# A change to a kernel

A Trainium2 kernel in Tile. Each change is traced through the code before it is run; then its result is given, and at the end why.

## The inputs

From the reference program:

~~~python
D_MODEL = 1024
BATCH = 1
SEQ = 2048
DEPTH = 1
PLE_DIM = 256
ATT_HEADS = 8
ATT_KV_HEADS = 2
HEAD_DIM = 64
WINDOW = 128
BLOCK = 128
D_ATT = ATT_HEADS * HEAD_DIM
D_KV = ATT_KV_HEADS * HEAD_DIM
D_RNN = D_MODEL - D_ATT
RNN_BLOCKS = 8
RNN_BLOCK_DIM = D_RNN // RNN_BLOCKS
RNN_CONV = 4
LRU_C = 8.0
D_MIX = D_ATT + D_RNN
D_IN = D_ATT + 2 * D_KV + 2 * D_RNN
D_FF = 3 * D_MODEL
FFN_CONV = 3
LN_EPS = 1e-5
ALPHA = float((2 * DEPTH) ** 0.25)
BETA = float((8 * DEPTH) ** -0.25)
kernel_name = "hymba_swa_sink_rglru_convglu_deepnorm"
_first_inputs = setup_inputs
_narrow_inputs = setup_inputs
~~~

The reference program's inputs, by name, type and shape:

~~~text
x: float32 [1, 2048, 1024]
p: float32 [1, 1, 2048, 256]
w_in: float32 [1, 1024, 1792]
attn_sinks: float32 [1, 8]
rnn_conv_w: float32 [1, 4, 512]
rnn_conv_b: float32 [1, 512]
gate_a_w: float32 [1, 8, 64, 64]
gate_a_b: float32 [1, 512]
gate_x_w: float32 [1, 8, 64, 64]
gate_x_b: float32 [1, 512]
lru_lambda: float32 [1, 512]
w_out: float32 [1, 1024, 1024]
ln1_g: float32 [1, 1024]
ln1_b: float32 [1, 1024]
w_ffn_up: float32 [1, 1024, 6144]
ffn_conv_w: float32 [1, 3, 3072]
ffn_conv_b: float32 [1, 3072]
w_ffn_down: float32 [1, 3072, 1024]
ple_gate_w: float32 [1, 1024, 1024]
ple_gate_b: float32 [1, 1024]
ple_proj: float32 [1, 256, 1024]
ln2_g: float32 [1, 1024]
ln2_b: float32 [1, 1024]
~~~

## The kernel

This version passes the check below. Lines that stand in the diff are not repeated here, as marked.

~~~python
from contextlib import ExitStack
import concourse.bass as bass
import concourse.tile as tile
from concourse import mybir
from concourse.masks import make_identity
from concourse._compat import with_exitstack
F32 = mybir.dt.float32
F32R = mybir.dt.float32r
U32 = mybir.dt.uint32
AF = mybir.ActivationFunctionType
ALU = mybir.AluOpType
AX = mybir.AxisListType
P = 128
T = 512
NCH = 4
DM = 1024
NF = 24
# ... lines 18 to 26 stand in the diff
def f(ap):
    return ap.bitcast(F32)
@with_exitstack
def kernel_body(
    ctx: ExitStack,
    tc: tile.TileContext,
    xt: bass.AP,
    xn: bass.AP,
    pt: bass.AP,
    w: bass.AP,
    gw: bass.AP,
    par: bass.AP,
    rows: bass.AP,
    sinks: bass.AP,
    out: bass.AP,
):
    nc = tc.nc
# ... lines 44 to 64 stand in the diff
        return t.rearrange("p (h s) -> p h s", h=4)
    def split_ps(src, hi, lo, scale=None):
        if scale is None:
            ACT.copy(hi, src)
            DVE.tensor_tensor(lo, src, f(hi), ALU.subtract)
        else:
            ACT.activation(hi, src, AF.Copy, scale=scale)
            DVE.scalar_tensor_tensor(lo, src, scale, f(hi), ALU.mult, ALU.subtract)
    def order(i, earlier):
        for e in earlier:
            tc.add_manual_dep(
                i.ins, e.ins.name,
                mybir.DependencyInfo(mybir.DependencyClass.NoSync, mybir.DependencyReason.DATA),
                reason="issue order")
        return i
    fences = [[], []]
    def fence():
        if fences[1]:
            fences[:] = [fences[1], []]
    def act(*a, **k):
        i = order(ACT.activation(*a, **k), fences[0])
        fences[1].append(i)
# ... lines 87 to 125 stand in the diff
        lam = sm("s4", 4)
        DVE.tensor_scalar(lam, pc(C_LAM, 4), -1.0, None, ALU.mult)
        ab = sm("s4", 4)
        DVE.tensor_tensor(ab, lam, pc(C_LAM, 4), ALU.max)
        ey = sm("s4", 4)
        act(ey, ab, AF.Exp, scale=-1.0)
        fence()
        y2 = cst.tile([P, 4], F32, tag="y2", name="y2")
        DVE.tensor_scalar(y2, ey, 2.0, None, ALU.add)
        zr = cst.tile([P, 4], F32, tag="zr", name="zr")
        DVE.reciprocal(zr, y2)
        DVE.tensor_tensor(zr, zr, ey, ALU.mult)
        z2 = cst.tile([P, 4], F32, tag="z2", name="z2")
        DVE.tensor_tensor(z2, zr, zr, ALU.mult)
        ser = cst.tile([P, 4], F32, tag="ser", name="ser")
        DVE.tensor_scalar(ser, z2, 1.0 / 19.0, 1.0 / 17.0, ALU.mult, ALU.add)
        for k in (15, 13, 11, 9, 7, 5, 3, 1):
            DVE.tensor_tensor(ser, ser, z2, ALU.mult)
            DVE.tensor_scalar(ser, ser, 1.0 / k, None, ALU.add)
        DVE.tensor_tensor(ser, ser, zr, ALU.mult)
        relu = sm("s4", 4)
        DVE.tensor_scalar(relu, lam, 0.0, None, ALU.max)
        sp = cst.tile([P, 4], F32, tag="sp", name="sp")
# ... lines 149 to 166 stand in the diff
        DVE.bn_aggr(mv, st)
        rs = sm("rs", 2)
        act(rs[:, 0:1], mv[:, 1:2], AF.Sqrt, bias=epst)
# ... lines 170 to 223 stand in the diff
                s = slice((2 * j + kind) * P, (2 * j + kind + 1) * P)
                mm3(pg, gwh[:, s], gwl[:, s], xch, xcl, True, True, after)
                act(dst, pg, AF.Sigmoid, bias=pc(bc + j))
            DVE.tensor_tensor(xcs[j], xcs[j], gi, ALU.mult)
            act(rt[:, 1, :], rt[:, 0, :], AF.Tanh, scale=p4sp[:, j:j + 1])
            rts.append(rt)
        for j in range(4):
            px = bank("acc")
            done = first_stage(px, W_IN + 6 + j, xh, xl)
            if c == 0 and j == 0:
                SP.dma_start(prm, par)
# ... lines 235 to 245 stand in the diff
            xch = tm("pch", F32R)
            xcl = tm("pcl", F32R)
            ACT.copy(xch, xc)
            DVE.tensor_tensor(xcl, xc, f(xch), ALU.subtract)
            xcs.append(xc)
            xsp.append((xch, xcl))
            if c == 0 and j == 0:
                gst = wst_p.tile([P, 1024], F32, tag="wst", name=nm("wst"))
                SP.dma_start(gst, gw)
            if c == 0 and j == 1:
                split_sb(gst, gwh, gwl)
            if j > 1:
                gates(j - 2, done[2:3])
        if c > 0:
            for t in (*kk, *kl):
                DVE.tensor_copy(t[:, 0:P], f(t[:, T:T + P]))
            for t in vs:
                DVE.tensor_copy(t[:, 0, :], f(t[:, 4, :]))
        pk = bank("a")
        done = first_stage(pk, W_IN + 0, xh, xl)
        for g in range(2):
            gp, op = HALF[g], HALF[1 - g]
            split_ps(pk[gp], kk[g][gp, P:], kl[g][gp, P:])
            DVE.tensor_copy(kk[g][op, P:], f(kk[g][gp, P:]))
            DVE.tensor_copy(kl[g][op, P:], f(kl[g][gp, P:]))
        gates(2, done[2:3])
        pv = bank("a")
        done = first_stage(pv, W_IN + 1, xh, xl)
        gates(3, done[2:3])
        fence()
        for j in range(4):
            act(rts[j][:, 1, :], rts[j][:, 1, :], AF.Sqrt)
        fence()
        for j in range(4):
            act(rts[j][:, 0, :], rts[j][:, 0, :], AF.Exp, scale=m8sp[:, j:j + 1])
        for j in range(4):
            a, s, xc = rts[j][:, 0, :], rts[j][:, 1, :], xcs[j]
            DVE.scalar_tensor_tensor(s, a, 1.0, s, ALU.add, ALU.mult)
            DVE.tensor_tensor(s, s, xc, ALU.mult)
            DVE.tensor_tensor_scan(xc, a, s, htail[:, j:j + 1], ALU.mult, ALU.add)
# ... lines 286 to 292 stand in the diff
            for g in range(2):
                gp, op = HALF[g], HALF[1 - g]
                split_ps(pq[gp], qs_[g][gp, j, :], qs_[g][op, j, :], scale=0.125)
            if j == 0:
                vtp = bank("b")
                for n in range(4):
                    order(PE.transpose(vtp[:, n * P:(n + 1) * P], vt[:, n * P:(n + 1) * P], ident), done[-1:])
                vb = tm("P")
                ACT.copy(vb, vtp)
                for g in range(2):
                    split_sb(v4(vb)[:, :, 64 * g:64 * g + 64], vs[g][:, 1:5, 0:64], vs[g][:, 1:5, 64:128])
        def scores(n, g):
            first_block = c == 0 and n == 0
            qs = slice(n * P, (n + 1) * P)
            k0 = P if first_block else 0
            mx = sm("mx", 4)
            scs = []
            for hb in range(2):
                sc = bank(("sc", "acc")[g])
                scv = sc.rearrange("p (h s) -> p h s", h=2)
                group = []
                for hh in range(2):
                    j = 2 * hb + hh
                    ks = slice(n * P + k0, n * P + 256)
                    o = scv[:, hh, k0:]
                    order(PE.matmul(o, qs_[g][:, j, qs], kk[g][:, ks], start=True, stop=False), group)
                    group = [PE.matmul(o, qs_[g][:, j, qs], kl[g][:, ks], start=False, stop=True)]
                prev = neg.unsqueeze(1).broadcast_to([P, 2, P]) if first_block else scv[:, :, 0:P]
                DVE.copy_predicated(scv[:, :, P:], upper.bitcast(U32).unsqueeze(1).broadcast_to([P, 2, P]), prev)
                DVE.tensor_reduce(mx[:, 2 * hb:2 * hb + 2], scv[:, :, P:], AX.X, ALU.max)
                scs.append(scv)
            return scs, mx, group
        def softmax(g, scs, mx):
            snkg = snk[:, 4 * g:4 * g + 4]
            nmx = sm("nmx", 4)
            DVE.scalar_tensor_tensor(nmx, mx, -1.0, nsnk[:, 4 * g:4 * g + 4], ALU.mult, ALU.min)
            es = sm("es", 4)
            DVE.tensor_tensor(es, snkg, nmx, ALU.add)
            act(es, es, AF.Exp)
            sums = sm("sums", 4)
            pe = tm("P")
            pev = v4(pe)
            for j in range(4):
                act(pev[:, j, :], scs[j // 2][:, j % 2, P:], AF.Exp,
                    bias=nmx[:, j:j + 1], accum_out=sums[:, j:j + 1])
            DVE.tensor_tensor(sums, sums, es, ALU.add)
            rin = sm("rin", 4)
            DVE.reciprocal(rin, sums)
            DVE.tensor_tensor(pev, pev, rin.unsqueeze(2).broadcast_to([P, 4, P]), ALU.mult)
            ptp = bank("b")
            for j in range(4):
                PE.transpose(ptp[:, j * P:(j + 1) * P], pe[:, j * P:(j + 1) * P], ident)
            ph = tm("ph", F32R)
            pl = tm("pl", F32R)
            split_ps(ptp, ph, pl)
            return ph, pl
        def weigh(n, g, ph, pl, after):
            first_block = c == 0 and n == 0
            qs = slice(n * P, (n + 1) * P)
            gp = HALF[g]
            pch = tm("pch", F32R)
            pcl = tm("pcl", F32R)
            for src, dst in ((ph, pch), (pl, pcl)):
                POOL.affine_select(out=v4(dst), in_=v4(f(src)), compare_op=ALU.is_ge, fill=0.0,
                                   base=0, pattern=[[0, 4], [1, P]], channel_multiplier=-1)
            po = bank("b")
            vc, vp = vs[g][:, n + 1, :], vs[g][:, n, :]
            order(PE.matmul(po, vc, pch, start=True, stop=False), after)
            PE.matmul(po, vc, pcl, start=False, stop=first_block)
            if not first_block:
                for t in (ph, pl):
                    POOL.affine_select(out=v4(t), in_=v4(f(t)), compare_op=ALU.is_gt, fill=0.0,
# ... lines 365 to 371 stand in the diff
            ACT.copy(ah, v4(at)[gp])
            DVE.tensor_tensor(al, v4(at)[gp], f(ah), ALU.subtract)
        items = [(n, g) for n in range(4) for g in range(2)]
        live, last_scores = {}, []
        for i in range(len(items) + LAG):
            sc_ = scores(*items[i]) if i < len(items) else (None, None, [])
            last_scores = sc_[2] or last_scores
            if i >= LAG:
                weigh(*items[i - LAG], *live.pop(i - LAG), sc_[2])
            if i < len(items):
                live[i] = softmax(items[i][1], sc_[0], sc_[1])
        ges = []
        for j in range(4):
            pg = bank("a")
            first_stage(pg, W_IN + 10 + j, xh, xl)
            if j % 2 == 0:
                gpair = tm("ln", cols=1024)
            ge = gpair[:, (j % 2) * 512:(j % 2) * 512 + 512]
            ACT.copy(ge, pg)
            ges.append(ge)
        fence()
        for j in range(4):
            ge = ges[j]
            act(ge, ge, AF.Gelu_apprx_tanh)
            DVE.tensor_tensor(ge, ge, xcs[j], ALU.mult)
            ACT.copy(mxh[1][:, j, :], ge)
# ... lines 398 to 404 stand in the diff
        g1, b1 = load_rows(0), load_rows(1)
        for dh in range(2):
            accs = [bank(("a", "acc")[t_ // 2]) for t_ in range(NTOK)]
            ws = [wunit(W_OUT + 4 * dh + u) for u in range(4)]
# ... lines 409 to 447 stand in the diff
            ws = [wunit(W_PG + 4 * dh + u) for u in range(4)]
            for t_ in range(NTOK):
# ... lines 450 to 513 stand in the diff
            ffn_conv_w, ffn_conv_b, w_ffn_down, ple_gate_w, ple_gate_b, ple_proj,
            ln2_g, ln2_b):
    import numpy as np
    A = lambda a: np.asarray(a)
    x2, p2 = A(x)[0], A(p)[0, 0]
    xt = x2.T.reshape(8, P, NCH, T).transpose(2, 1, 0, 3)
    xn = x2.reshape(NCH, NTOK, P, DM)
    pt = p2.T.reshape(2, P, NCH, T).transpose(2, 1, 0, 3)
    heads = np.concatenate([np.r_[j * 64:(j + 1) * 64, (4 + j) * 64:(5 + j) * 64] for j in range(4)])
    cols = np.concatenate([np.arange(512, 640), np.arange(640, 768), heads, np.arange(768, 1792)])
    def mtiles(m):
        k, n = m.shape
        return m.reshape(k // P, P, n // P, P).transpose(2, 1, 0, 3).reshape(n // P, P, 1024)
    def ktiles(m):
        k, n = m.shape
        return m.reshape(k // 256, 2, P, n // 512, 512).transpose(3, 0, 2, 1, 4).reshape(-1, P, 1024)
    up = mtiles(A(w_ffn_up)[0]).reshape(2, NF, P, 1024).transpose(1, 0, 2, 3).reshape(2 * NF, P, 1024)
    rows_out = np.concatenate([heads, np.arange(512, 1024)])
    w = np.concatenate([
        mtiles(A(w_in)[0][:, cols]),
        ktiles(A(w_out)[0][rows_out]),
        up,
        ktiles(A(w_ffn_down)[0]),
        ktiles(A(ple_gate_w)[0]),
        ktiles(A(ple_proj)[0]),
    ])
    ga, gx = A(gate_a_w)[0], A(gate_x_w)[0]
    gw = np.zeros((P, 8, P), ga.dtype)
    for j in range(4):
        for kind, g in enumerate((ga, gx)):
            for b in range(2):
                gw[64 * b:64 * b + 64, 2 * j + kind, 64 * b:64 * b + 64] = g[2 * j + b]
    ch = lambda a, n: A(a).reshape(-1, n, P).transpose(2, 1, 0).reshape(P, -1)
    par = np.concatenate([
        ch(A(rnn_conv_w)[0], 4), ch(A(rnn_conv_b)[0], 4), ch(A(gate_a_b)[0], 4),
        ch(A(gate_x_b)[0], 4), ch(A(lru_lambda)[0], 4), ch(A(ffn_conv_w)[0], NF),
        ch(A(ffn_conv_b)[0], NF)], axis=1)
    rows = np.stack([A(ln1_g)[0], A(ln1_b)[0], A(ple_gate_b)[0], A(ln2_g)[0], A(ln2_b)[0]])
    got = dict(xt=xt, xn=xn, pt=pt, w=w, gw=gw.reshape(P, 1024), par=par, rows=rows,
               sinks=A(attn_sinks))
    return {k: np.ascontiguousarray(v) for k, v in got.items()}
def kernel(**inputs):
    import concourse.bacc as _bacc
    from concourse.bass_utils import run_bass_kernel_spmd as _run
    nc = _bacc.Bacc("TRN2", target_bir_lowering=False, num_devices=1)
    laid = _layout(**inputs)
    arrays, args = {}, []
    for name in _INS:
        a = laid[name]
        arrays[f"in_{name}_dram"] = a
        args.append(nc.dram_tensor(f"in_{name}_dram", a.shape, mybir.dt.from_np(a.dtype), kind="ExternalInput").ap())
    args.append(nc.dram_tensor("out_0_dram", (NCH * T, DM), F32, kind="ExternalOutput").ap())
    with tile.TileContext(nc) as tc:
        kernel_body(tc, *args)
    r = _run(nc, [arrays], core_ids=[0])
    return r.results[0]["out_0_dram"].reshape(1, NCH * T, DM)
~~~

## The check

Each version is built for the chip and then run in the instruction-level simulator with its race detector on. The run must end, and the outputs must be finite and agree with the reference within bounds. A version can fail by a data race, a semaphore race, a deadlock, NaN or inf, wrong values, a read of memory that it has not written, or a refusal by the build. The simulator fills memory that was never written with NaN and refuses most reads of bytes that still belong to an earlier tile. Tile gives a tile its slot at its first write; tiles of one tag take their slots in the order in which the code first writes them, while other ready work may be reordered; a deadlock over slots is found when the kernel is built. The race detector takes semaphore waits and drains, with what follows from them, as order. Queue order serves between TensorE's matmuls and transposes, except in the row-tile case below; on another engine it does not order a compute instruction's write after an earlier compute instruction's read, whatever the distance. It also counts as data races, when nothing orders them, two engines on one PSUM bank and 32-partition quadrant, reads included; two matmuls from different row tiles of one tiling mode into one bank and quadrant; and two Pool instructions in which different Q7 cores both read or both write the same 16 partitions, the cores being counted from each operand's start partition. A wait on an engine's compute instruction covers its earlier compute instructions. Most reads of SBUF or PSUM bytes last written under another tensor's name are refused, padding included.

## Change 1, to the kernel above

~~~diff
--- before.py
+++ after.py
@@ -18,9 +18,11 @@
 NTOK = T // P
 HALF = (slice(0, 64), slice(64, 128))
 LAG = 3
-XB = T + 32
+XB = T + 8
+N8 = 13
 ALPHA = float(2.0 ** 0.25)
 EPS = 1e-5
+HX = ("B11", "T2", "B21", "T1", "T3", "T4", "B22")
 W_IN, W_OUT, W_UP, W_DOWN, W_PG, W_PP = 0, 14, 22, 70, 94, 102
 C_CW, C_CB, C_BA, C_BX, C_LAM, C_FW, C_FB = 0, 16, 20, 24, 28, 32, 104
 NPAR = 128
@@ -44,21 +46,26 @@
     ACT, DVE, POOL, PE, SP = nc.scalar, nc.vector, nc.gpsimd, nc.tensor, nc.sync
     cst = ctx.enter_context(tc.tile_pool(name="cst", bufs=1))
     wst_p = ctx.enter_context(tc.tile_pool(name="wst", bufs=3))
-    wsp_p = ctx.enter_context(tc.tile_pool(name="wsp", bufs=4))
-    t1_p = ctx.enter_context(tc.tile_pool(name="t1", bufs=4))
-    t2_p = ctx.enter_context(tc.tile_pool(name="t2", bufs=6))
-    r_p = ctx.enter_context(tc.tile_pool(name="r", bufs=4))
+    wb_p = ctx.enter_context(tc.tile_pool(name="wb", bufs=8))
+    h_p = ctx.enter_context(tc.tile_pool(name="h", bufs=N8))
     tmp = ctx.enter_context(tc.tile_pool(name="tmp", bufs=2))
+    xb_p = ctx.enter_context(tc.tile_pool(name="xb", bufs=2))
     sml = ctx.enter_context(tc.tile_pool(name="sml", bufs=4))
     ps = ctx.enter_context(tc.tile_pool(name="ps", bufs=2, space=bass.MemoryType.PSUM))
+    dr = ctx.enter_context(tc.tile_pool(name="dr", bufs=1, space=bass.MemoryType.DRAM))
     uid = [0]
     def nm(s):
         uid[0] += 1
         return f"{s}_{uid[0]}"
     def bank(tag):
         return ps.tile([P, 512], F32, tag=tag, name=nm(tag), bufs=2)
-    def tm(tag, dt=F32, cols=512, bufs=2):
-        return tmp.tile([P, cols], dt, tag=tag, name=nm(tag), bufs=bufs)
+    BUFS = dict(xc=3, xd=1, r=4)
+    def row():
+        return xb_p.tile([P, XB], F32, tag="xb", name=nm("xb"))
+    def tm(tag, dt=F32, cols=512):
+        return tmp.tile([P, cols], dt, tag=tag, name=nm(tag), bufs=BUFS.get(tag, 2))
+    def h8(name, shape, dt=F32R):
+        return h_p.tile(shape, dt, tag="h", name=nm(name))
     def sm(tag, cols):
         return sml.tile([P, cols], F32, tag=tag, name=nm(tag))
     def v4(t):
@@ -87,39 +94,36 @@
     def split_sb(src, hi, lo, eng=None):
         ACT.copy(hi, src)
         (eng or DVE).tensor_tensor(lo, src, f(hi), ALU.subtract)
-    turn = [0]
-    def wunit(i, spread=False):
+    def wblock(src, eng=None):
+        b = wb_p.tile([P, 2, 512], F32R, tag="wb", name=nm("wb"))
+        split_sb(src, b[:, 0, :], b[:, 1, :], eng)
+        return b
+    def wraw(i):
         st = wst_p.tile([P, 1024], F32, tag="wst", name=nm("wst"))
         SP.dma_start(st, w[i])
-        wh = wsp_p.tile([P, 1024], F32R, tag="wh", name=nm("wh"))
-        wl = wsp_p.tile([P, 1024], F32R, tag="wl", name=nm("wl"))
-        turn[0] += spread
-        split_sb(st, wh, wl, POOL if spread and turn[0] % 3 == 0 else DVE)
-        return wh, wl
-    def mm3(o, ah, al, bh, bl, first, last, after=()):
-        order(PE.matmul(o, ah, bh, start=first, stop=False), after)
-        PE.matmul(o, ah, bl, start=False, stop=False)
-        return PE.matmul(o, al, bh, start=False, stop=last)
+        return st
+    def wunit(i):
+        st = wraw(i)
+        return [wblock(st[:, h * 512:h * 512 + 512]) for h in range(2)]
+    def mm3(o, ah, al, bh, bl, first, last, after=(), more=False):
+        order(PE.matmul(o, ah, bh, start=first, stop=False, skip_group_check=more), after)
+        PE.matmul(o, ah, bl, start=False, stop=False, skip_group_check=more)
+        return PE.matmul(o, al, bh, start=False, stop=last, skip_group_check=more)
     ident = cst.tile([P, P], F32, tag="ident", name="ident")
     make_identity(nc, ident)
+    prm = cst.tile([P, NPAR], F32, tag="prm", name="prm")
     upper = cst.tile([P, P], F32, tag="upper", name="upper")
     POOL.memset(upper, 0.0)
     POOL.affine_select(out=upper, in_=upper, compare_op=ALU.is_ge, fill=1.0, base=0,
                        pattern=[[-1, P]], channel_multiplier=1)
     neg = cst.tile([P, P], F32, tag="neg", name="neg")
     POOL.memset(neg, -1.0e30)
-    prm = cst.tile([P, NPAR], F32, tag="prm", name="prm")
-    def pc(c, n=1):
-        return prm[:, c:c + n]
-    gwh = cst.tile([P, 1024], F32R, tag="gwh", name="gwh")
-    gwl = cst.tile([P, 1024], F32R, tag="gwl", name="gwl")
-    kk = [cst.tile([P, P + T], F32R, tag=f"kk{g}", name=f"kk{g}") for g in range(2)]
-    kl = [cst.tile([P, P + T], F32R, tag=f"kl{g}", name=f"kl{g}") for g in range(2)]
-    vs = [cst.tile([P, 5, P], F32R, tag=f"vs{g}", name=f"vs{g}") for g in range(2)]
     snk = cst.tile([P, 8], F32, tag="snk", name="snk")
     nsnk = cst.tile([P, 8], F32, tag="nsnk", name="nsnk")
     epst = cst.tile([P, 9], F32, tag="epst", name="epst")[:, 0:1]
     POOL.memset(epst, EPS)
+    def pc(c, n=1):
+        return prm[:, c:c + n]
     m8sp = cst.tile([P, 4], F32, tag="m8sp", name="m8sp")
     p4sp = cst.tile([P, 4], F32, tag="p4sp", name="p4sp")
     def decay_rates():
@@ -149,18 +153,20 @@
         DVE.scalar_tensor_tensor(sp, ser, 2.0, relu, ALU.mult, ALU.add)
         DVE.tensor_scalar(m8sp, sp, -8.0, None, ALU.mult)
         DVE.tensor_scalar(p4sp, sp, 4.0, None, ALU.mult)
-    xtail = cst.tile([P, 4, 3], F32, tag="xtail", name="xtail")
-    POOL.memset(xtail, 0.0)
-    htail = cst.tile([P, 4], F32, tag="htail", name="htail")
-    POOL.memset(htail, 0.0)
     gtail = cst.tile([P, NF, 2], F32, tag="gtail", name="gtail")
     POOL.memset(gtail, 0.0)
+    def scratch(name, shape, dt):
+        return dr.tile(shape, dt, tag=name, name=name)
+    rsd = [scratch(f"rsd{i}", [P, DM], F32) for i in range(NCH * NTOK)]
+    hfd = [scratch(f"hfd{s}", [P, 8, T], F32) for s in range(2)]
+    gd = [[scratch(f"gd{s}_{k}", [P, 4, 2 * T], F32) for k in range(NF // 4)] for s in range(2)]
+    hxd = [{n: scratch(f"hx{n}_{s}", [P, 2, 4, T], F32) for n in HX} for s in range(2)]
     def load_rows(i):
-        t = tmp.tile([P, 1024], F32, tag="ln", name=nm("ln"), bufs=2)
+        t = tm("ln", cols=1024)
         SP.dma_start(t, rows[i:i + 1].broadcast_to([P, 1024]))
         return t
     def layer_norm(rt, gt, bt):
-        st = sml.tile([P, 2, 6], F32, tag="st", name=nm("st"))
+        st = sml.tile([P, 2, 6], F32, tag="st", name=nm("st"), bufs=2)
         for h in range(2):
             DVE.bn_stats(st[:, h, :], rt[:, h * 512:(h + 1) * 512])
         mv = sm("mv", 2)
@@ -170,54 +176,75 @@
         DVE.reciprocal(rs[:, 1:2], rs[:, 0:1])
         DVE.scalar_tensor_tensor(rt, rt, mv[:, 0:1], gt, ALU.subtract, ALU.mult)
         DVE.scalar_tensor_tensor(rt, rt, rs[:, 1:2], bt, ALU.mult, ALU.add)
+    kv = [h8("kv", [P, 1920]) for _ in range(2)]
+    kk = [t[:, 0:P + T] for t in kv]
+    kl = [t[:, P + T:2 * (P + T)] for t in kv]
+    vs = [t[:, 2 * (P + T):].rearrange("p (n d) -> p n d", n=5) for t in kv]
+    gwt = h8("gw", [P, 2, 1024])
+    gwh, gwl = gwt[:, 0, :], gwt[:, 1, :]
+    xtail = cst.tile([P, 4, 3], F32, tag="xtail", name="xtail")
+    POOL.memset(xtail, 0.0)
+    htail = cst.tile([P, 4], F32, tag="htail", name="htail")
+    POOL.memset(htail, 0.0)
+    have_h = []
+    hx = [{}, {}]
+    def load_hx(s2, names, earlier):
+        for n in names:
+            hx[s2][n] = []
+            for m in range(2):
+                if (n, m) == (HX[-1], 1):
+                    ts = [tm(("pch", "pcl")[k % 2], F32R) for k in range(4)]
+                    for k in range(4):
+                        order(POOL.dma_start(f(ts[k]), hxd[s2][n][:, m, k, :]), earlier)
+                else:
+                    t = h8(n, [P, 4, T])
+                    order(POOL.dma_start(f(t), hxd[s2][n][:, m]), earlier)
+                    ts = [t[:, k, :] for k in range(4)]
+                hx[s2][n].append(ts)
     for c in range(NCH):
-        def t_pair(pool, tag):
-            hs = [pool.tile([P, 4, T], F32R, tag=tag, name=nm(tag + "h")) for _ in range(2)]
-            ls = [pool.tile([P, 4, T], F32R, tag=tag, name=nm(tag + "l")) for _ in range(2)]
-            return hs, ls
-        xh, xl = t_pair(t1_p, "t1")
+        def t_pair(name):
+            return [[h8(name + m, [P, 4, T]) for _ in range(2)] for m in "hl"]
+        xh, xl = t_pair("x")
         def x_flat(u):
             return [t[u // 2][:, 2 * (u % 2):2 * (u % 2) + 2, :].rearrange("p k t -> p (k t)") for t in (xh, xl)]
         ready = {}
         if c == 0:
-            st = [r_p.tile([P, 1024], F32, tag="r", name=nm("xst")),
+            st = [tm("r", cols=1024),
                   wst_p.tile([P, 1024], F32, tag="wst", name=nm("wst"))]
-            wh0 = wsp_p.tile([P, 1024], F32R, tag="wh", name=nm("wh"))
-            wl0 = wsp_p.tile([P, 1024], F32R, tag="wl", name=nm("wl"))
-            ready[W_IN + 6] = (wh0, wl0)
             xd = x_flat(0)
+            ready[W_IN + 6] = []
             for h in range(2):
                 hs = slice(h * 512, h * 512 + 512)
                 SP.dma_start(st[0][:, hs], xt[c, :, h, :])
                 SP.dma_start(st[1][:, hs], w[W_IN + 6][:, hs])
-                for t, (hi, lo) in zip(st, (xd, (wh0, wl0))):
-                    split_sb(t[:, hs], hi[:, hs], lo[:, hs])
+                split_sb(st[0][:, hs], xd[0][:, hs], xd[1][:, hs])
+                ready[W_IN + 6].append(wblock(st[1][:, hs]))
         for u in range(c == 0, 4):
             if c == 0:
-                st = r_p.tile([P, 1024], F32, tag="r", name=nm("xst"))
+                st = tm("r", cols=1024)
             else:
                 st = wst_p.tile([P, 1024], F32, tag="wst", name=nm("wst"))
-            SP.dma_start(st.rearrange("p (k t) -> p k t", k=2), xt[c, :, 2 * u:2 * u + 2, :])
+            order(SP.dma_start(st.rearrange("p (k t) -> p k t", k=2), xt[c, :, 2 * u:2 * u + 2, :]), have_h)
             hi, lo = x_flat(u)
             for h in range(2 - (c > 0)):
                 hs = slice(h * 512, 1024 if c else h * 512 + 512)
                 split_sb(st[:, hs], hi[:, hs], lo[:, hs])
-        def first_stage(o, unit, bh, bl, spread=False):
-            wh, wl = ready.get(unit) or wunit(unit, spread)
+        def first_stage(o, unit, bh, bl):
+            wb = ready.get(unit) or wunit(unit)
             marks = []
             for k in range(8):
-                s = slice(k * P, (k + 1) * P)
-                i = mm3(o, wh[:, s], wl[:, s], bh[k // 4][:, k % 4, :], bl[k // 4][:, k % 4, :],
+                b, s = wb[k // 4], slice((k % 4) * P, (k % 4) * P + P)
+                i = mm3(o, b[:, 0, s], b[:, 1, s], bh[k // 4][:, k % 4, :], bl[k // 4][:, k % 4, :],
                         k == 0, k == 7)
                 marks.append(i)
             return marks
-        mxh, mxl = t_pair(t2_p, "t2")
+        mxh, mxl = t_pair("m")
         if c == 0:
             ready[W_IN + 7] = wunit(W_IN + 7)
         rts, xcs, xsp = [], [], []
         def gates(j, after):
             xch, xcl = xsp[j]
-            rt = r_p.tile([P, 2, T], F32, tag="r", name=nm("rt"))
+            rt = tm("r", cols=1024).rearrange("p (a t) -> p a t", a=2)
             gi = tm("P")
             for kind, dst, bc in ((0, rt[:, 0, :], C_BA), (1, gi, C_BX)):
                 pg = bank("b")
@@ -235,11 +262,11 @@
                 SP.dma_start(snk, sinks.broadcast_to([P, 8]))
                 DVE.tensor_scalar(nsnk, snk, -1.0, None, ALU.mult)
                 decay_rates()
-            xb = tm("xb", cols=XB)
+            xb = row()
             POOL.tensor_copy(xb[:, 0:3], xtail[:, j, :])
             ACT.copy(xb[:, 3:3 + T], px)
             POOL.tensor_copy(xtail[:, j, :], xb[:, T:T + 3])
-            xc = tm("xc", bufs=4)
+            xc = tm("xc" if j < 3 else "xd")
             ACT.activation(xc, px, AF.Identity, bias=pc(C_CB + j), scale=pc(C_CW + 4 * j + 3))
             for t_ in (2, 1, 0):
                 DVE.scalar_tensor_tensor(xc, xb[:, t_:t_ + T], pc(C_CW + 4 * j + t_), xc, ALU.mult, ALU.add)
@@ -286,7 +313,7 @@
             POOL.tensor_copy(htail[:, j:j + 1], xc[:, T - 1:T])
         vt = tm("P")
         ACT.copy(vt, pv)
-        qs_ = [t2_p.tile([P, 4, T], F32R, tag="t2", name=nm("q")) for _ in range(2)]
+        qs_ = [h8("q", [P, 4, T]) for _ in range(2)]
         for j in range(4):
             pq = bank(("a", "acc")[j % 2])
             done = first_stage(pq, W_IN + 2 + j, xh, xl)
@@ -365,7 +392,7 @@
                                        base=0, pattern=[[0, 4], [-1, P]], channel_multiplier=1)
                 PE.matmul(po, vp, ph, start=False, stop=False)
                 PE.matmul(po, vp, pl, start=False, stop=True)
-            at = tm("xb", cols=XB)[:, 0:T]
+            at = row()[:, 0:T]
             ACT.copy(at[0:64], po[64:128])
             DVE.tensor_tensor(at[gp], po[0:64], at[0:64], ALU.add)
             ah, al = mxh[0][gp, :, qs], mxl[0][gp, :, qs]
@@ -398,7 +425,7 @@
             DVE.tensor_tensor(mxl[1][:, j, :], ge, f(mxh[1][:, j, :]), ALU.subtract)
         rs = []
         for t_ in range(NTOK):
-            rt = r_p.tile([P, DM], F32, tag="r", name=nm("r"))
+            rt = tm("r", cols=DM)
             SP.dma_start(rt, xn[c, t_])
             rs.append(rt)
         fence()
@@ -409,39 +436,66 @@
             for t_ in range(NTOK):
                 ts_ = slice(t_ * P, (t_ + 1) * P)
                 for k in range(8):
-                    wh, wl = ws[k // 2]
-                    s = slice((k % 2) * 512, (k % 2) * 512 + 512)
-                    mm3(accs[t_], mxh[k // 4][:, k % 4, ts_], mxl[k // 4][:, k % 4, ts_],
-                        wh[:, s], wl[:, s], k == 0, k == 7, last_scores)
+                    b = ws[k // 2][k % 2]
+                    mixed = mm3(accs[t_], mxh[k // 4][:, k % 4, ts_], mxl[k // 4][:, k % 4, ts_],
+                        b[:, 0, :], b[:, 1, :], k == 0, k == 7, last_scores)
                 d = rs[t_][:, dh * 512:(dh + 1) * 512]
                 DVE.scalar_tensor_tensor(d, d, ALPHA, accs[t_], ALU.mult, ALU.add)
-        hh_, hl_ = t_pair(t1_p, "t1")
+        hh_, hl_ = t_pair("h")
+        hf = [h8("hf", [P, 4, T], F32) for _ in range(2)]
         for t_ in range(NTOK):
             layer_norm(rs[t_], g1, b1)
             for u in range(2):
                 tp = bank("b")
                 for m in range(4):
                     k = 4 * u + m
-                    PE.transpose(tp[:, m * P:(m + 1) * P], rs[t_][:, k * P:(k + 1) * P], ident)
+                    have_h = [PE.transpose(tp[:, m * P:(m + 1) * P], rs[t_][:, k * P:(k + 1) * P], ident)]
                 tpv = tp.rearrange("p (m t) -> p m t", m=4)
                 split_ps(tpv, hh_[u][:, :, t_ * P:(t_ + 1) * P], hl_[u][:, :, t_ * P:(t_ + 1) * P])
+                ACT.copy(hf[u][:, :, t_ * P:(t_ + 1) * P], tpv)
+        if c == NCH - 1:
+            load_hx(0, HX[:1], last_scores)
+            load_hx(0, HX[1:3], [mixed])
+        s2 = c // 2
+        if c % 2 == 0:
+            for u, n in enumerate(("B11", "B21")):
+                for m, t in enumerate((hh_[u], hl_[u])):
+                    POOL.dma_start(hxd[s2][n][:, m], f(t))
+                POOL.dma_start(hfd[s2][:, 4 * u:4 * u + 4], hf[u])
+        else:
+            for m, t in enumerate((hh_[1], hl_[1])):
+                POOL.dma_start(hxd[s2]["B22"][:, m], f(t))
+        def combine(kt):
+            b12, b22 = hf[0][:, kt, :], hf[1][:, kt, :]
+            b11, b21 = row()[:, 0:T], row()[:, 0:T]
+            SP.dma_start(b11, hfd[s2][:, kt, :])
+            SP.dma_start(b21, hfd[s2][:, 4 + kt, :])
+            t3, t1, t2, t4 = (tm(t) for t in ("xc", "xc", "xc", "xd"))
+            DVE.tensor_tensor(t3, b22, b12, ALU.subtract)
+            DVE.tensor_tensor(t1, b12, b11, ALU.subtract)
+            DVE.tensor_tensor(t2, t3, b11, ALU.add)
+            DVE.tensor_tensor(t4, b21, t2, ALU.subtract)
+            for n, t in (("T2", t2), ("T1", t1), ("T3", t3), ("T4", t4)):
+                hi, lo = tm("pch", F32R), tm("pcl", F32R)
+                split_sb(t, hi, lo)
+                POOL.dma_start(hxd[s2][n][:, 0, kt, :], f(hi))
+                POOL.dma_start(hxd[s2][n][:, 1, kt, :], f(lo))
         fence()
         bg = load_rows(2)
         st = wst_p.tile([P, 1024], F32, tag="wst", name=nm("wst"))
         SP.dma_start(st.rearrange("p (k t) -> p k t", k=2), pt[c])
-        pt2 = t2_p.tile([P, 4, T], F32R, tag="t2", name=nm("pt2"))
+        pt2 = h8("pt", [P, 4, T])
         pth, ptl = pt2[:, 0:2, :], pt2[:, 2:4, :]
         split_sb(st, pth.rearrange("p k t -> p (k t)"), ptl.rearrange("p k t -> p (k t)"))
         for dh in range(2):
             pps = []
-            wh, wl = wunit(W_PP + dh)
+            wp = wunit(W_PP + dh)
             ds_ = slice(dh * 512, (dh + 1) * 512)
             for t_ in range(NTOK):
                 ts_ = slice(t_ * P, (t_ + 1) * P)
                 pp = bank("a")
                 for k in range(2):
-                    s = slice(k * 512, (k + 1) * 512)
-                    mm3(pp, pth[:, k, ts_], ptl[:, k, ts_], wh[:, s], wl[:, s], k == 0, k == 1)
+                    mm3(pp, pth[:, k, ts_], ptl[:, k, ts_], wp[k][:, 0, :], wp[k][:, 1, :], k == 0, k == 1)
                 pr = tm(("ph", "pl")[t_ % 2])
                 ACT.copy(pr, pp)
                 pps.append(pr)
@@ -450,64 +504,187 @@
                 ts_ = slice(t_ * P, (t_ + 1) * P)
                 acc = bank("acc")
                 for k in range(8):
-                    wh, wl = ws[k // 2]
-                    s = slice((k % 2) * 512, (k % 2) * 512 + 512)
-                    mm3(acc, hh_[k // 4][:, k % 4, ts_], hl_[k // 4][:, k % 4, ts_],
-                        wh[:, s], wl[:, s], k == 0, k == 7)
+                    b = ws[k // 2][k % 2]
+                    gated = mm3(acc, hh_[k // 4][:, k % 4, ts_], hl_[k // 4][:, k % 4, ts_],
+                        b[:, 0, :], b[:, 1, :], k == 0, k == 7)
                 sg = tm("P")
                 DVE.tensor_tensor(sg, acc, bg[:, ds_], ALU.add)
                 act(sg, sg, AF.Sigmoid)
                 DVE.tensor_tensor(sg, sg, pps[t_], ALU.mult)
                 d = rs[t_][:, ds_]
                 DVE.scalar_tensor_tensor(d, d, ALPHA, sg, ALU.mult, ALU.add)
+                if dh == 1:
+                    POOL.dma_start(rsd[c * NTOK + t_], rs[t_])
+                if c % 2 and t_ % 2 != dh:
+                    combine(2 * dh + t_ // 2)
+            if dh == 0:
+                half = [gated]
+        if c == NCH - 1:
+            load_hx(0, HX[3:6], half)
+            load_hx(0, HX[6:], [gated])
         fence()
-        gat = [t2_p.tile([P, 4, T], F32, tag="t2", name=nm("gat")) for _ in range(NF // 4)]
-        for ft in range(NF):
-            pg = bank("a")
-            first_stage(pg, W_UP + 2 * ft, hh_, hl_, True)
-            gb = tm("xb", cols=XB)
-            POOL.tensor_copy(gb[:, 0:2], gtail[:, ft, :])
-            ACT.copy(gb[:, 2:2 + T], pg)
-            POOL.tensor_copy(gtail[:, ft, :], gb[:, T:T + 2])
-            pu = bank("b")
-            first_stage(pu, W_UP + 2 * ft + 1, hh_, hl_, True)
-            gc = gat[ft // 4][:, ft % 4, :]
-            DVE.tensor_scalar(gc, gb[:, 2:2 + T], pc(C_FW + 3 * ft + 2), pc(C_FB + ft), ALU.mult, ALU.add)
+    later = []
+    def product(o, b, x, first):
+        for k in range(4):
+            s = slice(k * P, k * P + P)
+            mm3(o, b[:, 0, s], b[:, 1, s], x[0][k], x[1][k], first and k == 0, k == 3, more=True)
+    def up(s2):
+        x = hx[s2]
+        def conv(gc, src, xb, ft):
+            ACT.activation(gc, src, AF.Identity, bias=pc(C_FB + ft), scale=pc(C_FW + 3 * ft + 2))
             for t_ in (1, 0):
-                DVE.scalar_tensor_tensor(gc, gb[:, t_:t_ + T], pc(C_FW + 3 * ft + t_), gc, ALU.mult, ALU.add)
+                DVE.scalar_tensor_tensor(gc, xb[:, t_:t_ + T], pc(C_FW + 3 * ft + t_), gc, ALU.mult, ALU.add)
             act(gc, gc, AF.Gelu_apprx_tanh)
-            DVE.tensor_tensor(gc, gc, pu, ALU.mult)
-        accs = [[bank(tag) for _ in range(2)] for tag in ("acc", "sc", "a", "b")]
-        for kp in range(NF // 2):
-            gs = []
-            for k in range(2):
-                ft = 2 * kp + k
-                gh, gl = tm(("ph", "pch")[k], F32R), tm(("pl", "pcl")[k], F32R)
-                split_sb(gat[ft // 4][:, ft % 4, :], gh, gl)
-                gs.append((gh, gl))
-            for dh in range(2):
-                wh, wl = wunit(W_DOWN + 12 * dh + kp, True)
-                for t_ in range(NTOK):
-                    ts_ = slice(t_ * P, (t_ + 1) * P)
-                    for k in range(2):
-                        s = slice(k * 512, k * 512 + 512)
-                        mm3(accs[t_][dh], gs[k][0][:, ts_], gs[k][1][:, ts_], wh[:, s], wl[:, s],
+        def begin(ft):
+            rg, rv = wraw(W_UP + 2 * ft), wraw(W_UP + 2 * ft + 1)
+            a11, a12, a21, a22 = rg[:, 0:512], rg[:, 512:1024], rv[:, 0:512], rv[:, 512:1024]
+            s1, s2_, s4 = tm("xc"), tm("xc"), tm("xc")
+            DVE.tensor_tensor(s1, a21, a22, ALU.add)
+            w1 = wblock(a11)
+            DVE.tensor_tensor(s2_, s1, a11, ALU.subtract)
+            w6 = wblock(s2_)
+            w2 = wblock(a12)
+            w5 = wblock(s1)
+            DVE.tensor_tensor(a21, a11, a21, ALU.subtract)
+            w7 = wblock(a21)
+            w4 = wblock(a22)
+            DVE.tensor_tensor(s4, a12, s2_, ALU.subtract)
+            w3 = wblock(s4)
+            v = dict(ft=ft, w=(w1, w2, w3, w4, w5, w6, w7))
+            v["A"] = bank("a")
+            product(v["A"], w1, x["B11"], True)
+            v["p1"] = tm("P")
+            ACT.copy(v["p1"], v["A"])
+            return v
+        def middle(v):
+            ft, (w1, w2, w3, w4, w5, w6, w7) = v["ft"], v["w"]
+            p1 = v["p1"]
+            v["B"], v["C"] = bank("b"), bank("acc")
+            product(v["B"], w6, x["T2"], True)
+            v["u2"] = tm("ph")
+            DVE.tensor_tensor(v["u2"], v["B"], p1, ALU.add)
+            product(v["A"], w2, x["B21"], False)
+            xb = row()
+            POOL.tensor_copy(xb[:, 0:2], gtail[:, ft, :])
+            ACT.copy(xb[:, 2:2 + T], v["A"])
+            POOL.tensor_copy(gtail[:, ft, :], xb[:, T:T + 2])
+            v["gc"] = tm("pl")
+            conv(v["gc"], v["A"], xb, ft)
+            product(v["C"], w5, x["T1"], True)
+            product(v["B"], w7, x["T3"], False)
+            u3 = tm("xd")
+            DVE.tensor_tensor(u3, v["B"], p1, ALU.add)
+            v["val"] = tm("ph")
+            DVE.tensor_tensor(v["val"], v["C"], u3, ALU.add)
+        def end(v):
+            ft, (w1, w2, w3, w4, w5, w6, w7) = v["ft"], v["w"]
+            o = gd[s2][ft // 4][:, ft % 4, :]
+            product(v["B"], w4, x["T4"], False)
+            v1 = tm("xd")
+            DVE.tensor_tensor(v1, v["B"], v["p1"], ALU.add)
+            DVE.tensor_tensor(v["gc"], v["gc"], v1, ALU.mult)
+            SP.dma_start(o[:, 0:T], v["gc"])
+            product(v["C"], w3, x["B22"], False)
+            xb = row()
+            POOL.tensor_copy(xb[:, 0:2], gtail[:, ft, :])
+            g2 = xb[:, 2:2 + T]
+            DVE.tensor_tensor(g2, v["C"], v["u2"], ALU.add)
+            if s2 == 0:
+                POOL.tensor_copy(gtail[:, ft, :], xb[:, T:T + 2])
+            gc = tm("r", cols=1024)[:, 0:T]
+            conv(gc, g2, xb, ft)
+            DVE.tensor_tensor(gc, gc, v["val"], ALU.mult)
+            SP.dma_start(o[:, T:2 * T], gc)
+        with tc.manual_schedule(engines={mybir.EngineType.PE}):
+            v = begin(0)
+            middle(v)
+            while later:
+                later.pop(0)()
+            for ft in range(1, NF):
+                v2 = begin(ft)
+                end(v)
+                v = v2
+                middle(v)
+            end(v)
+    def down(s2):
+        marks = []
+        graws = {}
+        rows2 = load_rows(3), load_rows(4)
+        for ch in range(2):
+            c = 2 * s2 + ch
+            accs = [[bank(tag) for _ in range(2)] for tag in ("sc", "a", "b", "acc")]
+            rs = []
+            def gated_pair(kp):
+                if kp % 2 == 0:
+                    graws[0] = h8("graw", [P, 4, T], F32)
+                    order(SP.dma_start(graws[0], gd[s2][kp // 2][:, :, ch * T:ch * T + T]), marks[-3:-2])
+                b = h8("gb", [P, 2, 2, T])
+                for k in range(2):
+                    src = graws[0][:, 2 * (kp % 2) + k, :]
+                    order(ACT.copy(b[:, k, 0, :], src), marks[-2:-1])
+                    DVE.tensor_tensor(b[:, k, 1, :], src, f(b[:, k, 0, :]), ALU.subtract)
+                return b
+            def sums(kp, t_, dh, gb, wb):
+                ts_ = slice(t_ * P, (t_ + 1) * P)
+                for k in range(2):
+                    i = mm3(accs[t_][dh], gb[:, k, 0, ts_], gb[:, k, 1, ts_], wb[k][:, 0, :], wb[k][:, 1, :],
                             kp == 0 and k == 0, kp == NF // 2 - 1 and k == 1)
-        fence()
-        g2, b2 = load_rows(3), load_rows(4)
-        for t_ in range(NTOK):
-            for dh in range(2):
-                d = rs[t_][:, dh * 512:(dh + 1) * 512]
-                DVE.tensor_tensor(d, d, accs[t_][dh], ALU.add)
-            last = c == NCH - 1 and t_ == NTOK - 1
-            layer_norm(rs[t_], g2, b2)
-            o = out[(c * NTOK + t_) * P:(c * NTOK + t_ + 1) * P, :]
-            if last:
-                for h in range(2):
-                    SP.dma_start(o[:, h * 512:(h + 1) * 512], rs[t_][:, h * 512:(h + 1) * 512])
-            else:
-                SP.dma_start(o, rs[t_])
-        fence()
+                return i
+            def norm(t_, rs=rs, c=c):
+                layer_norm(rs[t_], *rows2)
+                o = out[(c * NTOK + t_) * P:(c * NTOK + t_ + 1) * P, :]
+                if c == NCH - 1 and t_ == NTOK - 1:
+                    for h in range(2):
+                        SP.dma_start(o[:, h * 512:(h + 1) * 512], rs[t_][:, h * 512:(h + 1) * 512])
+                else:
+                    SP.dma_start(o, rs[t_])
+            for kp in range(NF // 2 - 2):
+                gb = gated_pair(kp)
+                for dh in range(2):
+                    wb = wunit(W_DOWN + 12 * dh + kp)
+                    for t_ in range(NTOK):
+                        i = sums(kp, t_, dh, gb, wb)
+                    if dh == 0:
+                        marks.append(i)
+                if kp == 1:
+                    while later:
+                        later.pop(0)()
+                if kp == NF // 4:
+                    for t_ in range(NTOK):
+                        rt = tm("r", cols=DM)
+                        SP.dma_start(rt, rsd[c * NTOK + t_])
+                        rs.append(rt)
+                    if c == 1:
+                        load_hx(1, HX[:4], marks[-1:])
+            gbs, wbs = {}, {}
+            for kp in range(NF // 2 - 2, NF // 2):
+                gbs[kp] = gated_pair(kp)
+                marks.append(marks[-1])
+                for dh in range(2):
+                    wbs[kp, dh] = wunit(W_DOWN + 12 * dh + kp)
+            fence()
+            for t_ in range(NTOK):
+                for kp, dh in wbs:
+                    i = sums(kp, t_, dh, gbs[kp], wbs[kp, dh])
+                for dh in range(2):
+                    d = rs[t_][:, dh * 512:(dh + 1) * 512]
+                    DVE.tensor_tensor(d, d, accs[t_][dh], ALU.add)
+                if c == NCH - 1 or t_ < 2:
+                    norm(t_)
+            marks.append(i)
+            fence()
+            if c == 1:
+                load_hx(1, HX[4:], marks[-2:-1])
+            if c < NCH - 1:
+                def rest(norm=norm):
+                    fence()
+                    norm(2)
+                    norm(3)
+                    fence()
+                later.append(rest)
+    for s2 in range(2):
+        up(s2)
+        down(s2)
 _INS = ["xt", "xn", "pt", "w", "gw", "par", "rows", "sinks"]
 def _layout(x, p, w_in, attn_sinks, rnn_conv_w, rnn_conv_b, gate_a_w, gate_a_b,
             gate_x_w, gate_x_b, lru_lambda, w_out, ln1_g, ln1_b, w_ffn_up,
~~~

### Trace

1. Diff in order.
- Constants: `XB = T + 8`, `N8 = 13`, the `HX` names.
- Pools: `wb` (8), `h` (13) and `xb` (2) replace wsp/t1/t2/r. `dr` is DRAM. `tm` takes its counts from `BUFS`.
- Weights: `wunit` returns two `[P,2,512]` blocks; `mm3` gains `more`.
- State: `kv` and `gw` become `h` tiles. New scratch: `rsd`, `hfd`, `gd`, `hxd`.
- Chunk loop: x, m, q, h, hf and pt tiles all use tag `h`. `combine` writes T1..T4; `load_hx` fetches them.
- FFN: now `up(s2)` with seven products over PE-manual order, and `down(s2)` per chunk pair, with deferred `rest`.

2. SBUF is near the limit, so in bytes. `h` 13×8192 = 106496; `wb` 8×4096 = 32768; `wst` 12288; `xb` 2×2080 = 4160. `tmp`: r 16384, ln 8192, P 4096, xc 6144, xd 2048, ph/pl/pch/pcl 16384, together 53248. That gives 208960. `cst`: four 512-byte tiles, gtail 192, and small ones padded to 32 bytes, about 448, so 2688. `sml`: eight tags × 4 × 32 = 1024, plus st 2×64 = 128. Total 212800, against about 208 KiB. It fits narrowly if padding is 32 bytes per partition; the Trainium skill gives the limit only as about 208 KiB. PSUM has four tags × 2 = 8 banks.

3. Does the seven-product algebra hold? `mtiles` puts K-tiles 0..3 in columns 0:512, so a11/a12 are the gate halves and a21/a22 the value halves. `combine`: t3 = B22-B12, t1 = B12-B11, t2 = t3+B11, t4 = B21-t2 (negated T4). s1 = a21+a22, s2_ = s1-a11, a21 becomes a11-a21, s4 = a12-s2_. A = P1+P2 is the even gate. `u2` = P6+p1. B then gains P7, so `u3` = U3; `val` = P5+U3 is the odd value. After `w4`·T4, `v1` = U3-P4 in the usual sign, the even value. C = P5+P3, and C+`u2` is the odd gate. The `w` tuple order matches its unpacking. All four results are right.

4. Accumulation after a stop: `product(v["A"], w2, x["B21"], False)` starts with `start=False`. The Trainium skill's PSUM page says a matmul without the first flag adds where the bit is set, and that `last_mm` has no observable effect. Each of A, B, C owns a bank and opens with a full 512-column start. Reads between the groups (`p1`, `u2`, `u3`, `val`) touch the same tensor, so Tile serialises them against the later PE writes.

5. `h` slots, c=0: x 4, gw 1, kv 2, q 2, m 4 = 13. hh/hl 4 take the x slots after the last `first_stage`; hf 2 take q's; pt takes one of m's. For c=1, ending c=0 holds kv 2, gw 1, hh/hl 4, hf 2, pt 1 = 10. New x tiles have three free slots, and the fourth follows hf's DMA or pt's last product. No x tile is needed for those, so no cycle.

6. `h` slots, c=3: before `load_hx`, kv, gw, x and q are finished. hh/hl 4 + hf 2 + B11 2 = 8. T2 and B21 need 4, supplied with m's release after `mixed`; 12. pt makes 13. T1, T3, T4 and B22's m=0 need 7: hf 2 after the last `combine`, pt 1, hh/hl 4 after `gated`. Exactly 7, and every releaser stands earlier in code. B22's low half takes two `pch` and two `pcl`, after combine's uses; `up` uses neither tag.

7. Do `up`'s small tags lock? `wb`: after `middle(0)`, w3 and w4 remain, 6 free. `begin(1)` writes w1,w6,w2,w5,w7,w4, and w3 waits for the new w1. PE order is `begin(1)`'s w1 product, then `end(0)`'s w4 product, which needs only `u3` read from B, earlier DVE work. So w3(1) gets its slot. `p1` holds two P tiles across `begin`/`end`; u2 and val hold two `ph`, both freed in `end` before the next `middle`; `xd` holds u3 then v1, never both. `xc` 3 = s1,s2_,s4. ft=23 closes with `end(v)`.

8. `down`, ch=0: graw and gb rotate through slots freed by `up`. ch=1, kp=6: `load_hx(1, HX[:4])` pins 8, leaving 5: two graw and three gb at most in flight are enough. The final pair: gbs two, wbs 4 units × 2 blocks = exactly 8 `wb`, earlier blocks freed by kp=9 sums. `HX[4:]` needs 5, freed when the gbs finish; 13 again.

9. Deferred work: `rest` binds `norm` by default argument, and `norm` binds `rs`, `c`. For c=0 it runs at kp=1, before the r tiles of kp=6. For c=1 it runs in `up(1)` after `middle(0)`, before `end`'s first `tm("r")`. `rows2` is freed before `down(1)` loads its own. `fence` edges all run from earlier to later code.

10. Scratch reads: `hfd` written at even c, read at odd. hxd s2=0 is complete after c=1 and read at c=3; s2=1 is complete after c=3 and read in `down(0)`. `gd` halves: `o[:, 0:T]` even, `T:2*T` odd, read by `ch*T`. 4·(kp//2)+2·(kp%2)+k is ft=2kp+k. `rsd` is stored at dh=1, after both halves. DRAM tiles come from a pool, so these edges are tracked.

11. `kv` views: 640+640+640 = 1920. First-block paths skip the unwritten `[:,0:P]` and `vs[:,0]`. gtail: even tail written in `middle`, read in `end`, rewritten for s2=0 only, as s2=1's odd chunk is last. Rows of 520 cover T+3.

12. Legality: `POOL.dma_start(f(t), hxd…)` moves F32 to F32, no cast; the bits were already rounded by `split_sb` or `split_ps`. Whether the builder objects to an F32R matmul operand filled by an F32-view DMA is not stated in the Trainium skill. `skip_group_check` is a builder argument whose handling is not printed.

13. Weighing: no race, lock or wrong index was found. The riskiest new access is the thirteen-slot `load_hx` in c=3, closed by `load_hx(0, HX[6:], [gated])` standing after every releaser. Remaining doubts are the narrow margin and builder checks on F32R. The forecast is a pass.

Verdict before the run: it passes the check (chance of passing: 75 in 100).

### Result

The version passed the check. It also gave the right result on a Trainium2 chip.

## Why change 1 passed

A near version deadlocked:

~~~text
DeadlockException: Deadlock detected!
Tile xc_1548_8157 (needed by I-8161, InstTensorTensor from kernel.py::474) is waiting for a slot of tag 'xc' of pool 'tmp' (bufs=3); all of that tag's slots are held by xc_1530_8059, xc_1531_8060, xc_1532_8061.
Tile pch_1534_8067 (needed by I-8069, InstTensorCopy from kernel.py::95) is waiting for a slot of tag 'pch' of pool 'tmp' (bufs=2); all of that tag's slots are held by pch_1499_7940, pch_1501_7942.
Tile xb_1579_8297 (needed by I-8298, InstTensorCopy from kernel.py::565) is waiting for a slot of tag 'xb' of pool 'xb' (bufs=2); all of that tag's slots are held by xb_1546_8153, xb_1547_8154.
[cut]
~~~

From that version to this one:

~~~diff
--- before.py
+++ after.py
@@ -518,6 +518,9 @@
                 if c % 2 and t_ % 2 != dh:
                     combine(2 * dh + t_ // 2)
-            if c == NCH - 1 and dh == 0:
-                load_hx(0, HX[3:], [gated])
+            if dh == 0:
+                half = [gated]
+        if c == NCH - 1:
+            load_hx(0, HX[3:6], half)
+            load_hx(0, HX[6:], [gated])
         fence()
     later = []
~~~

The order that could most easily break is in chunk 3, where `load_hx` shares `pch` and `pcl` (2 slots each) with `combine`. For `(n, m) == (HX[-1], 1)`, the low half of B22, it takes two `pch` and two `pcl`. These stay held until the last `product(v["C"], w3, x["B22"], False)` of `up(0)`.

`combine(2)` and `combine(3)` run at dh=1 and also take `pch` and `pcl`. Tiles of one tag are first written in code order, so these combines must come first. `load_hx(0, HX[6:], [gated])`, placed after the dh loop, ensures that.

The near version called `load_hx(0, HX[3:], [gated])` at dh=0, before them. Its message shows `pch_1534_8067` waiting while `pch_1499_7940` and `pch_1501_7942` hold both slots. Counting the numbers that `nm` gives out, this is `combine(2)`'s first `hi`, blocked by the B22 tiles. `xc_1530` to `xc_1532` are that combine's `t3`, `t1`, `t2`, and the waiting `xc_1548` belongs to the next one.

The circle closes through `xc` and `xb`, which `up(0)` takes after the combines: the printed `xb_1579`, the row of `middle(0)`, waits on the next combine's `xb_1546` and `xb_1547`. By the code it closes through `h` too: those combines read `hf`, whose two `h` slots the loads need; `up(0)` needs the loads, and only its last B22 product frees `pch`. The deciding rule, slots taken in code order of first writes, comes from the stated check; the message fits it.

The trace in hindsight. Step 6 decided it: it places B22's low half "after combine's uses" and notes that "`up` uses neither tag". Its counts hold: 6 + 1 = 7 tiles needed, 2 + 1 + 4 = 7 slots released. Step 13 names the right line but describes the risk by the thirteen `h` slots; the near message shows the `pch` slots.

Step 2 recounts to 212800 bytes, narrowly under the limit of about 208 KiB; the build accepted it. The pass also settles step 12's doubts for this kernel: F32R operands filled through an F32-view DMA, and `skip_group_check`, whose handling is not printed. The chip's result was right too.

To carry over. When resident tiles take all the slots of a tag that an earlier stage still uses, and are held past that stage, check that every first write of that stage under the tag stands before the borrowing load in code order, including those in the remaining loop trips.
